# Filler matmuls on the tensor engine around the opening norm statistics and the first block of modulation sums

A Trainium2 kernel in Tile, reviewed for correctness before it was run.

## The reference

~~~python
import jax, jax.numpy as jnp
from jax import lax
import numpy as np
D_MODEL = 2048
BATCH = 1
SEQ = 256
DEPTH = 2
CTX_LEN = 256
GRID_W = 64
Q_BLOCK = 128
ROPE_THETA = 10000.0
EPS = 1e-6
GQA_HEADS = 8
GQA_KV_HEADS = 2
GQA_GROUP = GQA_HEADS // GQA_KV_HEADS
GQA_HEAD_DIM = 128
GQA_WIDTH = GQA_HEADS * GQA_HEAD_DIM
MLA_HEADS = 8
MLA_NOPE_DIM = 128
MLA_ROPE_DIM = 64
MLA_QK_DIM = MLA_NOPE_DIM + MLA_ROPE_DIM
MLA_V_DIM = 128
MLA_Q_RANK = 512
MLA_KV_RANK = 512
MLA_WIDTH = MLA_HEADS * MLA_V_DIM
D_MIX = GQA_WIDTH + MLA_WIDTH
IN_SIZES = (GQA_WIDTH, GQA_KV_HEADS * GQA_HEAD_DIM, GQA_KV_HEADS * GQA_HEAD_DIM, GQA_WIDTH,
            MLA_Q_RANK, MLA_KV_RANK, MLA_ROPE_DIM, MLA_WIDTH)
D_IN = GQA_WIDTH + 2 * GQA_KV_HEADS * GQA_HEAD_DIM + GQA_WIDTH + MLA_Q_RANK + MLA_KV_RANK + MLA_ROPE_DIM + MLA_WIDTH
kernel_name = "hybrid_gqa_mla_prefix_dit"
def rms_norm(x, g):
    xf = x.astype(jnp.float32)
    y = xf * lax.rsqrt(jnp.mean(xf * xf, axis=-1, keepdims=True) + EPS)
    return (y * g.astype(jnp.float32)).astype(x.dtype)
def axial_rope_tables(n_tokens, rot_dim, dtype):
    rows = n_tokens // GRID_W
    row = jnp.repeat(jnp.arange(rows, dtype=jnp.float32), GRID_W)
    col = jnp.tile(jnp.arange(GRID_W, dtype=jnp.float32), rows)
    n_freq = rot_dim // 4
    inv = ROPE_THETA ** (-jnp.arange(n_freq, dtype=jnp.float32) / n_freq)
    ang = jnp.concatenate([row[:, None] * inv[None], col[:, None] * inv[None]], axis=-1)
    return jnp.cos(ang).astype(dtype), jnp.sin(ang).astype(dtype)
def apply_rope(x, tables):
    cos, sin = tables
    cos, sin = cos[None, :, None, :], sin[None, :, None, :]
    x1, x2 = jnp.split(x, 2, axis=-1)
    return jnp.concatenate([x1 * cos - x2 * sin, x2 * cos + x1 * sin], axis=-1)
def block_attention(q, k, v):
    B, Sq, Hk, G, Dk = q.shape
    nb = Sq // Q_BLOCK
    scale = Dk ** -0.5
    qb = q.reshape(B, nb, Q_BLOCK, Hk, G, Dk).swapaxes(0, 1)
    def one_block(qblk):
        s = jnp.einsum('bqhgd,bshd->bhgqs', qblk, k).astype(jnp.float32) * scale
        p = jax.nn.softmax(s, axis=-1).astype(v.dtype)
        return jnp.einsum('bhgqs,bshd->bqhgd', p, v)
    o = lax.map(one_block, qb)
    return o.swapaxes(0, 1).reshape(B, Sq, Hk * G * v.shape[-1])
def mixer_inputs(h, w_in, q_gain, k_gain, cq_gain, ckv_gain, w_uq, w_ukv, rope_gqa, rope_mla):
    B, S, _ = h.shape
    p = h @ w_in
    offsets = [int(o) for o in np.cumsum(IN_SIZES)[:-1]]
    q, k, v, g_gqa, cq, ckv, kr, g_mla = jnp.split(p, offsets, axis=-1)
    q = rms_norm(q.reshape(B, S, GQA_HEADS, GQA_HEAD_DIM), q_gain)
    k = rms_norm(k.reshape(B, S, GQA_KV_HEADS, GQA_HEAD_DIM), k_gain)
    v = v.reshape(B, S, GQA_KV_HEADS, GQA_HEAD_DIM)
    qm = (rms_norm(cq, cq_gain) @ w_uq).reshape(B, S, MLA_HEADS, MLA_QK_DIM)
    q_nope, q_rope = qm[..., :MLA_NOPE_DIM], qm[..., MLA_NOPE_DIM:]
    kvm = (rms_norm(ckv, ckv_gain) @ w_ukv).reshape(B, S, MLA_HEADS, MLA_NOPE_DIM + MLA_V_DIM)
    k_nope, v_mla = kvm[..., :MLA_NOPE_DIM], kvm[..., MLA_NOPE_DIM:]
    kr = kr.reshape(B, S, 1, MLA_ROPE_DIM)
    if rope_gqa is not None:
        q = apply_rope(q, rope_gqa)
        k = apply_rope(k, rope_gqa)
        q_rope = apply_rope(q_rope, rope_mla)
        kr = apply_rope(kr, rope_mla)
    q = q.reshape(B, S, GQA_KV_HEADS, GQA_GROUP, GQA_HEAD_DIM)
    q_mla = jnp.concatenate([q_nope, q_rope], axis=-1)[:, :, :, None, :]
    k_mla = jnp.concatenate([k_nope, jnp.broadcast_to(kr, (B, S, MLA_HEADS, MLA_ROPE_DIM))], axis=-1)
    return (q, k, v, g_gqa), (q_mla, k_mla, v_mla, g_mla)
def merge_groups(o_gqa, g_gqa, o_mla, g_mla, w_out):
    y = jnp.concatenate([o_gqa * jax.nn.silu(g_gqa), o_mla * jax.nn.silu(g_mla)], axis=-1)
    return y @ w_out
def setup_inputs(seed: int = 0) -> dict:
    key = jax.random.key(seed)
    ks = jax.random.split(key, 16)
    f = jnp.float32
    nrm = lambda k, shape, s: jax.random.normal(k, shape, f) * s
    return {
        "x": nrm(ks[0], (BATCH, SEQ, D_MODEL), 1.0),
        "c": nrm(ks[1], (BATCH, D_MODEL), 1.0),
        "ctx": nrm(ks[2], (BATCH, CTX_LEN, D_MODEL), 1.0),
        "c_ctx": nrm(ks[3], (D_MODEL,), 1.0),
        "w_ada": nrm(ks[4], (DEPTH, D_MODEL, 3 * D_MODEL), 0.5 * D_MODEL ** -0.5),
        "b_ada": nrm(ks[5], (DEPTH, 3 * D_MODEL), 0.01),
        "norm_g": 1.0 + nrm(ks[6], (DEPTH, D_MODEL), 0.02),
        "w_in": nrm(ks[7], (DEPTH, D_MODEL, D_IN), D_MODEL ** -0.5),
        "q_gain": 1.0 + nrm(ks[8], (DEPTH, GQA_HEAD_DIM), 0.02),
        "k_gain": 1.0 + nrm(ks[9], (DEPTH, GQA_HEAD_DIM), 0.02),
        "cq_gain": 1.0 + nrm(ks[10], (DEPTH, MLA_Q_RANK), 0.02),
        "ckv_gain": 1.0 + nrm(ks[11], (DEPTH, MLA_KV_RANK), 0.02),
        "w_uq": nrm(ks[12], (DEPTH, MLA_Q_RANK, MLA_HEADS * MLA_QK_DIM), MLA_Q_RANK ** -0.5),
        "w_ukv": nrm(ks[13], (DEPTH, MLA_KV_RANK, MLA_HEADS * (MLA_NOPE_DIM + MLA_V_DIM)), MLA_KV_RANK ** -0.5),
        "w_out": nrm(ks[14], (DEPTH, D_MIX, D_MODEL), D_MIX ** -0.5),
        "final_g": 1.0 + nrm(ks[15], (D_MODEL,), 0.02),
    }
def reference(x, c, ctx, c_ctx, w_ada, b_ada, norm_g, w_in, q_gain, k_gain, cq_gain, ckv_gain,
              w_uq, w_ukv, w_out, final_g):
    n_tok = x.shape[1]
    ROWS = n_tok // GRID_W
    rope_gqa = axial_rope_tables(ROWS * GRID_W, GQA_HEAD_DIM, x.dtype)
    rope_mla = axial_rope_tables(ROWS * GRID_W, MLA_ROPE_DIM, x.dtype)
    xc = ctx
    sc = jax.nn.silu(c)
    sc_ctx = jax.nn.silu(c_ctx)
    for l in range(DEPTH):
        shift, scale, gate = jnp.split(sc @ w_ada[l] + b_ada[l], 3, axis=-1)
        shift_c, scale_c, gate_c = jnp.split(sc_ctx @ w_ada[l] + b_ada[l], 3, axis=-1)
        h_lat = rms_norm(x, norm_g[l]) * (1.0 + scale[:, None]) + shift[:, None]
        h_ctx = rms_norm(xc, norm_g[l]) * (1.0 + scale_c) + shift_c
        lat_a, lat_b = mixer_inputs(h_lat, w_in[l], q_gain[l], k_gain[l], cq_gain[l], ckv_gain[l],
                                    w_uq[l], w_ukv[l], rope_gqa, rope_mla)
        ctx_a, ctx_b = mixer_inputs(h_ctx, w_in[l], q_gain[l], k_gain[l], cq_gain[l], ckv_gain[l],
                                    w_uq[l], w_ukv[l], None, None)
        o_a = block_attention(lat_a[0], jnp.concatenate([ctx_a[1], lat_a[1]], axis=1),
                              jnp.concatenate([ctx_a[2], lat_a[2]], axis=1))
        o_b = block_attention(lat_b[0], jnp.concatenate([ctx_b[1], lat_b[1]], axis=1),
                              jnp.concatenate([ctx_b[2], lat_b[2]], axis=1))
        x = x + gate[:, None] * merge_groups(o_a, lat_a[3], o_b, lat_b[3], w_out[l])
        if l < DEPTH - 1:
            oc_a = block_attention(ctx_a[0], ctx_a[1], ctx_a[2])
            oc_b = block_attention(ctx_b[0], ctx_b[1], ctx_b[2])
            xc = xc + gate_c * merge_groups(oc_a, ctx_a[3], oc_b, ctx_b[3], w_out[l])
    return rms_norm(x, final_g)
_drawn_inputs = setup_inputs
def setup_inputs(seed=0):
    import zlib
    import numpy as np
    out = dict(_drawn_inputs(seed))
    spreads = {}
    factors = {'ctx': 3.851,
     'b_ada': 8.0,
     'norm_g': 8.0,
     'q_gain': 8.0,
     'k_gain': 8.0,
     'cq_gain': 8.0,
     'ckv_gain': 8.0,
     'w_uq': 3.664,
     'final_g': 2.746}
    for name, (base, spread) in spreads.items():
        noise = np.random.default_rng([zlib.crc32(name.encode()), seed]).standard_normal(out[name].shape)
        drawn = base * np.exp(spread * noise) if base else spread * noise
        out[name] = __import__('jax').numpy.asarray(drawn.astype(out[name].dtype))
    for name, factor in factors.items():
        out[name] = (out[name] * factor).astype(out[name].dtype)
    return out
~~~

## The kernel before

This version passed the check below.

Parts that the change does not touch are left out, as marked.

~~~python
from contextlib import ExitStack, nullcontext
from itertools import islice
import numpy as np
import concourse.bass as bass
import concourse.tile as tile
from concourse import mybir
F32 = mybir.dt.float32
F32R = mybir.dt.float32r
BF16 = mybir.dt.bfloat16
AF = mybir.ActivationFunctionType
ALU = mybir.AluOpType
AX = mybir.AxisListType
PSUM = bass.MemoryType.PSUM
DRAM = bass.MemoryType.DRAM
P = 128
D = 2048
KT = D // P
DEPTH = 2
EPS = 1e-6
LAT, CTX = (0, 1), (2, 3)
ALL = (0, 1, 2, 3)
C_KV, C_Q, C_GA, C_CQ, C_CKV, C_GM = 1024, 0, 1536, 2560, 3072, 3648
K_ID, K_SEL, K_MC, K_MS, K_N = 0, 128, 132, 260, 388
V_QG, V_KG, V_NG, V_BSH, V_BSC, V_BG, V_N = 0, 128, 256, 272, 288, 304, 320
NB_BLK, NB_RAW, NB_HI, NB_LO, NB_RAD = 14, 4, 3, 2, 3
NB_PT, NB_P, NB_TMP = 2, 3, 4
NB_ACC, NB_ATT = 4, 4
FILL = (1, 0, 1, 0, 1, 1, 1, 0)
POOL_LO = 5
NG = 2
BG_LATER = 1500
BGS, BG0, BG1, BG3, BG2 = 5.0, 1.3, 1.1, 0.5, 0.4
TCKW = {"schedule_with_timeline_sim": True}
def fr(ap):
    return ap.bitcast(F32)
class Net:
    def __init__(self, ctx, tc, a):
        self.tc, self.nc, self.a = tc, tc.nc, a
        ep = lambda name, **kw: ctx.enter_context(tc.tile_pool(name=name, **kw))
# ... lines 40 to 51 left out
        self.nlo = self.nw = 0
        self.start, self.hold = True, False
        self.ra = self.order = None
    def nm(self, s):
        self.n += 1
        return f"{s}_{self.n}"
    def blk(self, s, dt=F32):
        return self.bp.tile([P, 2048], dt, tag="blk", name=self.nm(s))
    def tmp(self, s="tmp"):
        return self.tp.tile([P, 512], F32, tag="tmp", name=self.nm(s), bufs=NB_TMP)
    def sm(self, *shape):
        n = int(np.prod(shape))
        t = self.sp.tile([P, 16], F32, tag="sm", name=self.nm("sm"))[:, :n]
        if len(shape) == 2:
            t = t.rearrange("p (a b) -> p a b", a=shape[0])
        return t
    def bank(self, tag):
        bufs = {"acc": NB_ACC, "att": NB_ATT}[tag]
        return self.ps.tile([P, 512], F32, tag=tag, name=self.nm(tag), bufs=bufs)
    def raw(self, src, k, w, tag="raw"):
        t = self.wp.tile([P, 1024], F32, tag=tag, name=self.nm(tag), bufs=NB_RAW if tag == "raw" else NB_RAD)
        v = t[:, : k * w].rearrange("p (k n) -> p k n", k=k)
        after = self.ra if self.start else self.last if tag == "rad" else None
        with self.tc.issue_after(after.ins) if after else nullcontext():
            i = self.nc.sync.dma_start(out=v, in_=src.rearrange("(k p) n -> p k n", p=P))
        if tag == "raw":
            self.last = i
        return t, v
    def behind(self, on=True):
        return self.tc.issue_after(self.last.ins) if on else nullcontext()
    def wtile(self, src, k, w):
        nc = self.nc
        self.nw += 1
        t = self.raw(src, k, w, "rad" if self.start and self.nw % 3 == 0 else "raw")[0][:, : k * w]
        h = self.wp.tile([P, 1024], F32R, tag="hi", name=self.nm("hi"))[:, : k * w]
        lo = self.wp.tile([P, 1024], F32R, tag="lo", name=self.nm("lo"), bufs=NB_LO)[:, : k * w]
        self.nlo += 1
        e = nc.gpsimd if POOL_LO and self.nlo % POOL_LO == 0 else nc.vector
        n = k * w
        nc.scalar.copy(h, t)
        for c in (slice(0, n // 2), slice(n // 2, n)):
            e.tensor_tensor(out=lo[:, c], in0=t[:, c], in1=fr(h[:, c]), op=ALU.subtract)
        self.bg_due += self.bg_rate
        while self.bg and self.bg_due >= 1.0 and not self.hold:
            self.bg_due -= 1.0
            self.bg_step()
        if not self.bg:
            self.bg_due = 0.0
        v = lambda z: z.rearrange("p (k n) -> p k n", k=k)
        return v(h), v(lo)
    def bg_step(self):
        while self.bg:
            try:
                next(self.bg[0])
                return
            except StopIteration:
                self.bg.pop(0)
    def bg_flush(self, n=0):
        while len(self.bg) > n:
            self.bg_step()
    def mm3(self, out, lhs, rhs, first, last):
        (ah, al), (bh, bl) = lhs, rhs
        mm = self.nc.tensor.matmul
        mm(out, lhsT=ah, rhs=bh, start=first, stop=False)
        mm(out, lhsT=al, rhs=bh, start=False, stop=False)
        return mm(out, lhsT=ah, rhs=bl, start=False, stop=last)
    def split(self, hi, lo, src):
        self.nc.scalar.copy(hi, src)
        self.nc.vector.tensor_tensor(out=lo, in0=src, in1=fr(hi), op=ALU.subtract)
    def rsqrt(self, out, ss, n, d):
        shape = list(ss.shape)
        t = self.sm(*shape[1:])
        self.nc.gpsimd.tensor_scalar(out=t, in0=ss, scalar1=d / n, scalar2=EPS * d, op0=ALU.mult, op1=ALU.add)
        h = self.nhalf[:, : int(np.prod(shape[1:]))]
        if len(shape) == 3:
            h = h.rearrange("p (a b) -> p a b", a=shape[1])
        self.nc.gpsimd.tensor_tensor(out=out, in0=t, in1=h, op=ALU.pow)
    def setup(self):
        nc, a = self.nc, self.a
        cv = self.cp.tile([P, KT, 2], F32, name="cv")
        nc.sync.dma_start(out=cv, in_=a["cv"])
        self.nhalf = self.cp.tile([P, 16], F32, name="nhalf")
        nc.gpsimd.memset(self.nhalf, -0.5)
        self.ones = self.cp.tile([P, P], F32, name="ones")
        nc.gpsimd.memset(self.ones, 1.0)
        self.scp = self.cp.tile([P, KT, 34], F32, name="scp")
        nc.gpsimd.memset(self.scp, 0.0)
        nc.scalar.activation(self.scp[:, :, 2:4], cv, AF.Silu)
    def spread_c(self):
        nc = self.nc
        cr = self.tmp("cr")[: 2 * KT, :P]
        nc.sync.dma_start(out=cr, in_=self.a["cr"].rearrange("v (k p) -> (v k) p", p=P))
        nc.scalar.activation(cr, cr, AF.Silu)
        self.sc_d = self.dp.tile([2, D], F32, name="sc_d")
        nc.sync.dma_start(out=self.sc_d.rearrange("v (k p) -> (v k) p", p=P), in_=cr)
    def constants(self):
        nc, a = self.nc, self.a
        k = self.cp.tile([P, K_N], F32, name="k")
        nc.sync.dma_start(out=k, in_=a["consts"])
        self.ident = k[:, K_ID : K_ID + P]
        self.sel = k[:, K_SEL : K_SEL + 4]
        r4 = lambda o, w: k[:, o : o + 2 * w].rearrange("p (t c) -> p t c", t=2)
        self.cos_m, self.sin_m = r4(K_MC, 64), r4(K_MS, 64)
        self.vec, self.mod, self.gate_d = [], [], []
        for l in range(DEPTH):
            self.vec.append(self.cp.tile([P, V_N], F32, name=f"vec{l}"))
            self.mod.append([self.cp.tile([P, KT, 2], F32, name=f"mod{l}{j}") for j in range(2)])
            self.gate_d.append(self.dp.tile([2, D], F32, name=f"gate_d{l}"))
        self.y_d = [self.dp.tile([P, 4, 512], F32, name=f"y_d{c}") for c in range(2)]
        self.xres = self.dp.tile([2 * P, D], F32, name="xres")
    def ada_store(self, l, kind, f, c0):
        nc = self.nc
        k0, n = c0 // P, f.shape[1]
        wide = lambda o: self.vec[l][:, o + k0 : o + k0 + n].unsqueeze(2).broadcast_to([P, n, 2])
        out = self.mod[l][kind][:, k0 : k0 + n, :]
        nc.vector.tensor_tensor(out=out, in0=f, in1=wide(V_BSC if kind else V_BSH), op=ALU.add)
        if kind:
            nc.vector.scalar_tensor_tensor(out=out, in0=out, scalar=1.0, in1=wide(V_NG), op0=ALU.add, op1=ALU.mult)
    def ada_pe(self, l, c0, w, ahead=False):
        nc = self.nc
        n = 2048 // w
        at = [(kind, m) for kind in (1, 0) for m in range(0, KT, n)]
        def load(kind, m):
            r = self.blk("ra").rearrange("p (k n) -> p k n", k=n)
            wa = self.a["w_ada0"][m * P : (m + n) * P, kind * D + c0 : kind * D + c0 + w]
            self.ra = nc.sync.dma_start(out=r, in_=wa.rearrange("(k p) n -> p k n", p=P))
            return r
        runs = [at[i : i + 2] for i in range(0, len(at), 2)]
        rs = {}
        if ahead:
            rs = {z: load(*z) for z in at}
            yield
        ps = self.bank("att")[:, :w]
        for run in runs:
            if not ahead:
                rs = {z: load(*z) for z in run}
            for j, (kind, m) in enumerate(run[::-1]):
                for i in range(n):
                    g = i % 4
                    o = 2 if kind else 0
                    with self.after(None if c0 else self.order), self.tc.high_priority():
                        nc.tensor.matmul(
                            ps[32 * g : 32 * g + 32, :],
                            lhsT=self.scp[:, m + i, o : o + 32],
                            rhs=rs[kind, m][:, i, :],
                            start=run is runs[0] and j == 0 and i < 4,
                            stop=run is runs[-1] and j == 1 and i >= n - 4,
                        )
            if run is not runs[-1]:
                yield
        part = self.tmp("part")[:, :w]
        nc.scalar.copy(part, ps)
        n = w // P
        f = self.bank("att")[:, : 4 * n].rearrange("p (k v) -> p k v", k=n)
        for i in range(n):
            nc.tensor.matmul(f[:, i, :], lhsT=part[:, i * P : (i + 1) * P], rhs=self.sel, start=True, stop=True)
        for kind in (1, 0):
            o = 0 if kind else 2
            self.ada_store(l, kind, f[:, :, o : o + 2], c0)
        yield
    def cb_tile(self):
        return self.tp.tile([P, 2, 1024], F32, tag="cb", name=self.nm("cb"), bufs=2)
    def ada_half(self, half, work):
        nc = self.nc
        hs = slice(half * 1024, half * 1024 + 1024)
        if half not in self.cb:
            self.cb[half] = self.cb_tile()
            with self.behind():
                nc.sync.dma_start(out=self.cb[half], in_=self.sc_d[:, hs].partition_broadcast(P))
        cb = self.cb[half]
        for l, kind, vs in work:
            if (l, kind) not in self.sums:
                self.sums[l, kind] = [self.cp.tile([P, KT, len(vs)], F32, name=self.nm("as"), tag=f"as{kind}{h}") for h in range(2)]
            out = self.sums[l, kind][half]
            r0 = (0 if l == 0 else D + kind * D)
            for k in range(KT):
                r = self.raw(self.a["w_adaT"][r0 + k * P : r0 + (k + 1) * P, hs], 1, 1024, "rad")[1][:, 0, :]
                for v in vs:
                    o = out[:, k, v : v + 1]
                    for i in range(NG):
                        cs = slice(i * 1024 // NG, (i + 1) * 1024 // NG)
                        junk = self.tp.tile([P, 1024 // NG], BF16, tag="junk", name=self.nm("junk"), bufs=1)
                        with self.tc.high_priority(offset=-BG_LATER):
                            nc.vector.tensor_tensor_reduce(
                                out=junk, in0=r[:, cs], in1=cb[:, v, cs], scale=1.0, scalar=o if i else 0.0, op0=ALU.mult, op1=ALU.add, accum_out=o
                            )
                yield
    def ada_done(self, l, kind):
        nc = self.nc
        s0, s1 = self.sums[l, kind]
        nv = s0.shape[2]
        nc.vector.tensor_tensor(out=s0, in0=s0, in1=s1, op=ALU.add)
        if kind < 2:
            self.ada_store(l, kind, s0, 0)
            return
        g = self.tmp("g")[:, : nv * KT].rearrange("p (v k) -> p v k", v=nv)
        b = self.vec[l][:, V_BG : V_BG + KT].unsqueeze(1).broadcast_to([P, nv, KT])
        nc.vector.tensor_tensor(out=g, in0=s0.rearrange("p k v -> p v k"), in1=b, op=ALU.add)
        ps = self.bank("att")[: nv * KT, :P]
        nc.tensor.transpose(ps, g.rearrange("p v k -> p (v k)"), self.ident)
        o = self.tmp("gr")[: nv * KT, :P]
        nc.vector.tensor_copy(o, ps)
        nc.sync.dma_start(out=self.gate_d[l].rearrange("v (k p) -> (v k) p", p=P)[: nv * KT, :], in_=o)
    def ada_rest(self):
        b, m = (0, 1), [(1, 1, (0, 1)), (1, 0, (0, 1))]
        yield from self.ada_half(0, [(0, 2, b)])
        yield from self.ada_half(1, [(0, 2, b)])
        self.ada_done(0, 2)
        with self.behind():
            self.nc.sync.dma_start(out=self.vec[1], in_=self.a["vecs"][1])
        yield from self.ada_half(1, m)
        yield from self.ada_half(0, m)
        self.ada_done(1, 1)
        self.ada_done(1, 0)
        self.ada_l1 = True
        yield from self.ada_half(0, [(1, 2, (0,))])
        yield from self.ada_half(1, [(1, 2, (0,))])
        self.ada_done(1, 2)
    def ssq(self, x, out):
        for i in range(4):
            self.ssq1(x[:, i * 512 : (i + 1) * 512], out[:, i : i + 1])
    def ssq1(self, x, out):
        self.nc.scalar.activation(self.tmp("junk"), x, AF.Square, accum_out=out)
    def xnorm(self, x, ss4):
        nc = self.nc
        ss, r = self.sm(1), self.sm(1)
        nc.vector.tensor_reduce(out=ss, in_=ss4, axis=AX.X, op=ALU.add)
        self.rsqrt(r, ss, D, 1.0)
        nc.vector.tensor_scalar(out=x, in0=x, scalar1=r, scalar2=None, op0=ALU.mult)
    def stream(self):
        nc = self.nc
        fs = [self.v4t(self.blk("xT")) for _ in range(4)]
        b = self.bank("acc")
        for i in range(0, KT, 2):
            f = fs[i // 4][:, i % 4 : i % 4 + 2, :]
            nc.sync.dma_start(out=f, in_=self.a["xT"][i * P : (i + 2) * P, :].rearrange("(k p) t -> p k t", p=P))
            t = [self.tmp("sq") for _ in range(2)]
            for k in range(2):
                nc.scalar.activation(t[k], f[:, k, :], AF.Square)
            nc.vector.tensor_tensor(out=t[0], in0=t[0], in1=t[1], op=ALU.add)
            for j in ALL:
                ts = slice(j * P, j * P + P)
                nc.tensor.matmul(b[:, ts], lhsT=t[0][:, ts], rhs=self.ones, start=i == 0 and j == 0, stop=i == KT - 2 and j == 3)
        ss, r = self.sm(4), self.sm(4)
        nc.vector.tensor_copy(ss, b[:, ::P])
        self.rsqrt(r, ss, D, 1.0)
        wide = lambda z, a: z.unsqueeze(a).broadcast_to([P, 4, P])
        d = self.tmp("d")
        nc.vector.tensor_tensor(out=d.rearrange("p (t c) -> p t c", t=4), in0=wide(self.ident, 1), in1=wide(r, 2), op=ALU.mult)
        b = self.bank("acc")
        self.order = nc.tensor.matmul(b, lhsT=self.ones, rhs=d, start=True, stop=True)
        rb = self.cp.tile([P, 512], F32, name="rb")
        nc.scalar.copy(rb, b)
        return fs, rb
    def mod_T(self, k0, n, s, f, rb):
        nc = self.nc
        hi, lo = self.hT[k0 // 4]
        cs = slice(s * 256, s * 256 + 256)
        for k in range(k0, k0 + n):
            shift, scale = (self.mod[0][j][:, k, s : s + 1] for j in range(2))
            x, h, l = (z[:, k % 4, cs] for z in (f, hi, lo))
            nc.vector.scalar_tensor_tensor(out=x, in0=x, scalar=scale, in1=rb[:, cs], op0=ALU.mult, op1=ALU.mult)
            nc.scalar.activation(h, x, AF.Identity, bias=shift)
            nc.vector.scalar_tensor_tensor(out=l, in0=x, scalar=shift, in1=fr(h), op0=ALU.add, op1=ALU.subtract)
    def mod_part(self, l, k0, s, src, f):
        hi, lo = self.hT[k0 // 4]
        cs = slice(s * 256, s * 256 + 256)
        n = src.shape[1]
        for i in range(n):
            shift, scale = (self.mod[l][j][:, k0 + i, s : s + 1] for j in range(2))
            if i == 0:
                self.nc.vector.tensor_scalar(out=f[:, i, :], in0=src[:, i, :], scalar1=scale, scalar2=shift, op0=ALU.mult, op1=ALU.add)
            else:
                self.nc.scalar.activation(f[:, i, :], src[:, i, :], AF.Identity, bias=shift, scale=scale)
        j = k0 % 4
        self.split(hi[:, j : j + n, cs], lo[:, j : j + n, cs], f)
    def xT_pair(self, k0, xs):
        b = self.bank("att").rearrange("p (k t) -> p k t", k=2)
        for k in range(2):
            for t in range(2):
                self.nc.tensor.transpose(b[:, k, t * P : (t + 1) * P], xs[t][:, (k0 + k) * P : (k0 + k + 1) * P], self.ident)
        return b
    def norm_stream(self, l, s, xs):
        for k0 in range(0, KT, 2):
            b = self.xT_pair(k0, xs)
            self.mod_part(l, k0, s, b, self.tp.tile([P, 2, 256], F32, tag="p", name=self.nm("f"), bufs=NB_P))
    def h(self, kt, c):
        hi, lo = self.hT[kt // 4]
        return hi[:, kt % 4, c], lo[:, kt % 4, c]
    def proj_tok(self, l, c0, w, kts, ts, evac):
        wi = self.a["w_in"][l]
        banks = {}
        kts = list(kts)
        n = min(2, len(kts))
        for i in range(0, len(kts), n):
            k0 = kts[i]
            wh, wl = self.wtile(wi[k0 * P : (k0 + n) * P, c0 : c0 + w], n, w)
            for t in ts:
                if i == 0:
                    banks[t] = self.bank("acc")
                for k in range(n):
                    self.mm3(
                        banks[t][:, :w],
                        self.h(k0 + k, slice(t * P, t * P + P)),
                        (wh[:, k, :], wl[:, k, :]),
                        i == 0 and k == 0,
                        i == len(kts) - n and k == n - 1,
                    )
                if i == len(kts) - n:
                    evac(t, banks[t][:, :w])
    def proj_feat(self, l, c0, n, kts, out, mode, silu):
        nc = self.nc
        wi = self.a["w_in"][l]
        banks = [self.bank("acc") for _ in range(4)]
        kts = list(kts)
        m = min(2, len(kts))
        for k0 in kts[::m]:
            wh, wl = self.wtile(wi[k0 * P : (k0 + m) * P, c0 : c0 + 512], m, 512)
            for f in range(4):
                fs = slice(f * P, f * P + P)
                for k in range(m):
                    self.mm3(
                        banks[f][:, :n],
                        (wh[:, k, fs], wl[:, k, fs]),
                        self.h(k0 + k, slice(0, n)),
                        k0 == kts[0] and k == 0,
                        k0 == kts[-m] and k == m - 1,
                    )
                if k0 == kts[-m]:
                    self.evac_into(lambda f: out[:, f, :n], mode)(f, banks[f][:, :n])
        if silu:
            nc.scalar.activation(out[:, :, :n], out[:, :, :n], AF.Silu)
    def evac_into(self, dst, mode):
        nc = self.nc
        def f(t, ps):
            o = dst(t)
            if mode == "add":
                nc.vector.tensor_tensor(out=o, in0=ps, in1=o, op=ALU.add)
            elif t % 2:
                nc.scalar.copy(o, ps)
            else:
                nc.vector.tensor_copy(o, ps)
        return f
    def rope(self, x, heads, half, cos, sin, out):
        nc = self.nc
        n = heads * 2 * half
        ta, tb = self.tmp("ra")[:, :n], self.tmp("rb")[:, :n]
        v = lambda z: z.rearrange("p (h w c) -> p h w c", h=heads, w=2)
        bc = lambda z: z.unsqueeze(1).broadcast_to([P, heads, 2 * half])
        nc.vector.tensor_tensor(out=ta.rearrange("p (h c) -> p h c", h=heads), in0=x.rearrange("p (h c) -> p h c", h=heads), in1=bc(cos), op=ALU.mult)
        for w in range(2):
            nc.vector.tensor_tensor(
                out=v(tb)[:, :, w, :],
                in0=v(x)[:, :, 1 - w, :],
                in1=sin[:, w * half : (w + 1) * half].unsqueeze(1).broadcast_to([P, heads, half]),
                op=ALU.mult,
            )
        if out is not None:
            nc.gpsimd.tensor_tensor(out=out, in0=ta, in1=tb, op=ALU.add)
        return ta, tb
    def tables(self, l):
        nc = self.nc
        out = []
        cs = self.tmp("cs").rearrange("p (t c) -> p t c", t=4)
        nc.sync.dma_start(out=cs, in_=self.a["rope"])
        for o in (V_QG, V_KG):
            g = self.vec[l][:, o : o + P]
            gc = self.cp.tile([P, 2, P], F32, name=self.nm("gc"), tag=f"gc{o}")
            gs = self.cp.tile([P, 2, P], F32, name=self.nm("gs"), tag=f"gs{o}")
            nc.gpsimd.tensor_tensor(out=gc, in0=cs[:, 0:2, :], in1=g.unsqueeze(1).broadcast_to([P, 2, P]), op=ALU.mult)
            for w in range(2):
                nc.gpsimd.tensor_tensor(
                    out=gs[:, :, w * 64 : w * 64 + 64],
                    in0=cs[:, 2:4, w * 64 : w * 64 + 64],
                    in1=g[:, (1 - w) * 64 : (2 - w) * 64].unsqueeze(1).broadcast_to([P, 2, 64]),
                    op=ALU.mult,
                )
            out.append((gc, gs, g))
        return out
    def head_ss(self, x, heads, out, n, d):
        nc = self.nc
        t = self.tmp("sq")[:, : heads * P]
        ss = self.sm(heads)
        nc.scalar.activation(t, x, AF.Square)
        nc.vector.tensor_reduce(out=ss, in_=t.rearrange("p (h c) -> p h c", h=heads), axis=AX.X, op=ALU.add)
        self.rsqrt(out, ss, n, d)
    def gain_rope(self, x, heads, t, tab):
        gc, gs, g = tab
        if t in LAT:
            self.rope(x, heads, 64, gc[:, t, :], gs[:, t, :], x)
        else:
            v = x.rearrange("p (h c) -> p h c", h=heads)
            self.nc.gpsimd.tensor_tensor(out=v, in0=v, in1=g.unsqueeze(1).broadcast_to([P, heads, P]), op=ALU.mult)
    def transposed(self, x, n, hi, lo):
        b = self.bank("att")[:, : n * P].rearrange("p (n t) -> p n t", n=n)
        for i in range(n):
            self.nc.tensor.transpose(b[:, i, :], x[:, i * P : (i + 1) * P], self.ident)
        self.split(hi, lo, b)
    def post_q(self, acc, c, t, qT):
        x = acc[:, t, :]
        self.head_ss(x, 4, self.scq[:, t, 4 * c : 4 * c + 4], P, float(P))
        self.gain_rope(x, 4, t, self.tab[0])
        ts = slice(t * P, t * P + P)
        self.transposed(x, 4, qT[0][:, :, ts], qT[1][:, :, ts])
    def post_kv(self, acc, t):
        nc = self.nc
        x = acc[:, t, 0:256]
        r = self.sm(2)
        self.head_ss(x, 2, r, P, 1.0)
        v = x.rearrange("p (h c) -> p h c", h=2)
# ... lines 462 to 476 left out
    def post_ckv(self, acc, kr, t, ckvT):
# ... lines 478 to 485 left out
        if t in LAT:
            parts = self.rope(kr[:, t, :], 1, 32, self.cos_m[:, t, :], self.sin_m[:, t, :], None)
        b = self.bank("att")[:, :P]
        nc.tensor.transpose(b, self.twice(parts, 0, 1), self.ident)
        kr_hi, kr_lh = self.krT[:, 0, ts], self.krT[:, 1, ts]
        nc.scalar.copy(kr_hi[0:64], b[0:64])
        nc.scalar.copy(kr_lh[64:128], b[64:128])
        nc.vector.tensor_tensor(out=kr_lh[0:64], in0=b[0:64], in1=fr(kr_hi[0:64]), op=ALU.subtract)
    def softmax(self, s, score, sc):
# ... lines 495 to 499 left out
        for j in range(2):
            if s == 0 or j == 0:
                b = self.bank("att")
                t = self.tp.tile([P, 512], F32, tag="p", name=self.nm("p"), bufs=NB_P)
            c = slice(0, 512) if s == 0 else slice(j * nk, j * nk + nk)
# ... lines 505 to 507 left out
            for i, (q, k) in enumerate(score):
                self.order = nc.tensor.matmul(banks[j], lhsT=q[:, qs], rhs=k[:, ks], start=i == 0, stop=i == len(score) - 1)
        groups = ((0,), (1,)) if s == 0 else ((0, 1),)
        for js in groups:
# ... lines 512 to 521 left out
    def mix(self, s, pr, vh, y):
# ... lines 523 to 525 left out
        for i in range(0, len(kts), 2):
            b = self.bank("att").rearrange("p (k t) -> p k t", k=2)
            for k in range(2):
                for j in range(2):
                    nc.tensor.transpose(b[:, k, j * P : (j + 1) * P], pr[j][:, (i + k) * P : (i + k + 1) * P], self.ident)
            pt = [self.tp.tile([P, 2, 256], F32R, tag=f"pt{z}", name=self.nm("pt"), bufs=NB_PT) for z in range(2)]
            self.split(pt[0], pt[1], b)
            pts += [(pt[0][:, k, :], pt[1][:, k, :]) for k in range(2)]
        o = self.bank("acc" if self.fill else "att")[:, :256]
        for i, kt in enumerate(kts):
            self.order = self.mm3(o, vh(kt), pts[i], i == 0, i == len(kts) - 1)
        yo = y[:, s * 256 : s * 256 + 256]
        nc.vector.tensor_tensor(out=yo, in0=o, in1=yo, op=ALU.mult)
    def attend(self, units, fill=None, prev=None, last=True):
        step = lambda: next(fill, None) if fill else None
        self.fill = fill and not last
        for i, u in enumerate(units + [None] * last):
            cur = (u, self.softmax(*u[:3])) if u else None
# ... lines 544 to 563 left out
    def twice(self, parts, h0, n):
        x = self.tmp("tw")[:, : n * P]
        v = x.rearrange("p (h w c) -> p h w c", h=n, w=2)
        ins = [z[:, h0 * 64 : (h0 + n) * 64].rearrange("p (h c) -> p h c", h=n).unsqueeze(2).broadcast_to([P, n, 2, 64]) for z in parts]
        if len(ins) == 2:
            self.nc.gpsimd.tensor_tensor(out=v, in0=ins[0], in1=ins[1], op=ALU.add)
        else:
            self.nc.vector.tensor_copy(v, ins[0])
        return x
    def post_qr(self, t, ps):
# ... lines 574 to 578 left out
        for g in range(2):
            x = self.twice(parts, 4 * g, 4)
            b = self.bank("att").rearrange("p (h t) -> p h t", h=4)
            for i in range(4):
                nc.tensor.transpose(b[:, i, :], x[:, i * P : (i + 1) * P], self.ident)
            o = self.qrT[g][:, :, ts]
            nc.scalar.copy(o, b)
            nc.vector.tensor_tensor(out=o[64:128], in0=b[64:128], in1=fr(o[64:128]), op=ALU.subtract)
    def mla_qr(self, l, ts):
        wq = self.a["w_uq"][l]
        banks = {}
        for k0 in (0, 2):
            wh, wl = self.wtile(wq[k0 * P : (k0 + 2) * P, 1024:1536], 2, 512)
            for t in ts:
                if k0 == 0:
                    banks[t] = self.bank("acc")
                for k in range(2):
                    cs = slice(t * P, t * P + P)
                    self.mm3(
                        banks[t],
                        (self.cqT[0][:, k0 + k, cs], self.cqT[1][:, k0 + k, cs]),
                        (wh[:, k, :], wl[:, k, :]),
                        k0 == 0 and k == 0,
                        k0 == 2 and k == 1,
                    )
        for t in ts:
            self.post_qr(t, banks[t])
    def mla_pair(self, l, p, nq):
# ... lines 607 to 612 left out
        def steps():
            for w, src, dst, n in ((wkv, self.ckvT, kn, 512), (wq, self.cqT, qn, nq)):
                wh, wl = self.wtile(w[:, cs], 4, 256)
                for h in range(2):
                    b = self.bank("acc")[:, :n]
                    hs = slice(h * P, h * P + P)
                    with self.after(self.order):
                        for k in range(4):
                            self.mm3(b, (wh[:, k, hs], wl[:, k, hs]), (src[0][:, k, :n], src[1][:, k, :n]), k == 0, k == 3)
# ... lines 622 to 624 left out
            for t in range(0, 4, 2):
                b = self.bank("acc").rearrange("p (t c) -> p t c", t=2)
                with self.after(self.order):
                    for j in range(2):
                        ts = slice((t + j) * P, (t + j + 1) * P)
# ... lines 630 to 634 left out
    def after(self, i):
        return self.tc.issue_after(i.ins) if i else nullcontext()
    def mla_heads(self, p, kvq, g, streams, *fill):
        kn, vm, qn = kvq
# ... lines 639 to 664 left out
    def out_steps(self, l, c, heads, ys, ts, xs, done=None, apart=False):
# ... lines 666 to 677 left out
        for h0, t in order:
# ... lines 679 to 681 left out
            if h0 == heads[0]:
                banks[t] = self.bank("acc")
            tsl = slice(t * P, t * P + P)
            with self.after(last):
                for k in range(2):
                    h = h0 + k
                    yh, yl = ys[h // 4]
                    mm = self.mm3(
                        banks[t],
                        (yh[:, h % 4, tsl], yl[:, h % 4, tsl]),
# ... lines 692 to 695 left out
            if h0 == h0s[-1]:
                last = mm if apart else None
                o = self.tmp("go")
                xc = xs[t][:, c * 512 : (c + 1) * 512]
                nc.vector.tensor_tensor(out=o, in0=banks[t], in1=gates[t // 2], op=ALU.mult)
                e = nc.vector if l == 1 and c == 3 else nc.gpsimd
                e.tensor_tensor(out=xc, in0=xc, in1=o, op=ALU.add)
                if done:
# ... lines 704 to 706 left out
    def layer_common(self, l):
        nc = self.nc
        self.tab = self.tables(l)
        self.scq = self.cp.tile([P, 4, 8], F32, name=self.nm("scq"), tag="scq")
        self.scm = self.cp.tile([P, 4], F32, name=self.nm("scm"), tag="scm")
# ... lines 712 to 725 left out
    def new_krT(self):
        self.krT = self.cp.tile([P, 2, 512], F32R, name=self.nm("krT"), tag="krT")
        self.nc.gpsimd.memset(fr(self.krT[64:128, 0, :]), 0.0)
    def layer0(self):
# ... lines 730 to 749 left out
        kr = self.cp.tile([P, 4, 64], F32, name="kr0", tag="kr")
        def run(name, kts, mode, post=None):
# ... lines 752 to 765 left out
            elif name == "g0":
                self.proj_feat(l, C_GA, 512, kts, dst, mode, KT - 1 in kts)
            else:
                c0 = {"kv": C_KV, "q0": C_Q, "q1": C_Q + 512, "cq": C_CQ}[name]
                e = self.evac_into(whole, mode)
                def ev(t, ps):
                    e(t, ps)
                    if post:
                        post(t)
                self.proj_tok(l, c0, 512, kts, ALL, ev)
        for p, nxt, bg in zip(parts, parts[1:], bgs[1:]):
            self.bg += bg
# ... lines 778 to 780 left out
            self.bg_rate = BGS
            todo = True
            for j in ("kv", "q0", "q1", "g0"):
                self.hold = ahead and j in ("kv", "q0")
                run(j, p, "add" if p[0] else "copy")
                if ahead and j == "q0":
                    next(bg[0])
                if todo and not self.bg:
                    modulated(nxt)
                    todo = False
# ... lines 791 to 802 left out
        def gate(i):
# ... lines 804 to 807 left out
            gs[i] = self.v4t(self.blk("g"))
            c0 = C_GA + 512 * i if i < 2 else C_GM + 512 * (i - 2)
            self.proj_feat(l, c0, 512, range(KT), gs[i], "copy", True)
        for c in range(2):
            qT = self.pairT("qT")
# ... lines 813 to 816 left out
        gate(2)
        full = range(KT)
        self.lat_gain(l, 0)
        cq = acc["cq"] = self.v4t(self.blk("cq"))
# ... lines 821 to 875 left out
    def layer1(self):
# ... lines 877 to 880 left out
        kr = self.cp.tile([P, 4, 64], F32, name="kr1", tag="kr")
# ... lines 882 to 884 left out
        self.new_krT()
        full = range(KT)
        self.lat_gain(l, 1)
        for ts in (CTX, LAT):
# ... lines 889 to 903 left out
        def gate(i):
            if i % 2 == 0:
                gs[i], gs[i + 1] = self.pairT("g", 256, F32)
            c0 = C_GA + 512 * i if i < 2 else C_GM + 512 * (i - 2)
            self.proj_feat(l, c0, 256, full, gs[i], "copy", True)
        for c in range(2):
            qT = self.pairT("qT", 256)
# ... lines 911 to 973 left out
def build(tc, a):
    with ExitStack() as ctx:
        net = Net(ctx, tc, a)
        net.setup()
        net.layer0()
        net.layer1()
def _rope(n, dim):
    rows = n // 64
    row = np.repeat(np.arange(rows, dtype=np.float32), 64)
    col = np.tile(np.arange(64, dtype=np.float32), rows)
# ... lines 984 to 1000 left out
def layout(x, c, ctx, c_ctx, w_ada, b_ada, norm_g, w_in, q_gain, k_gain, cq_gain, ckv_gain, w_uq, w_ukv, w_out, final_g):
    A = lambda z: np.asarray(z)
    fm = lambda z: A(z).reshape(DEPTH, KT, P).transpose(0, 2, 1)
    rep = lambda z: np.broadcast_to(A(z)[:, None, :], (DEPTH, P, A(z).shape[-1]))
    b = A(b_ada).reshape(DEPTH, 3, D)
# ... lines 1006 to 1008 left out
    r = {
# ... lines 1010 to 1012 left out
        "xT": np.concatenate([A(x)[0], A(ctx)[0]], axis=0).T,
        "cv": np.stack([A(c)[0].reshape(KT, P), A(c_ctx).reshape(KT, P)], axis=-1).transpose(1, 0, 2),
        "consts": consts,
        "vecs": np.concatenate([rep(q_gain), rep(k_gain), fm(norm_g), fm(b[:, 0]), fm(b[:, 1]), fm(b[:, 2])], axis=-1),
# ... lines 1017 to 1027 left out
def declare(nc, arrays):
    a = {k: nc.dram_tensor(f"in_{k}", v.shape, mybir.dt.from_np(v.dtype), kind="ExternalInput").ap() for k, v in arrays.items()}
    a["out"] = nc.dram_tensor("out_0", (256, D), F32, kind="ExternalOutput").ap()
    return a
def kernel(**inputs):
# ... lines 1033 to 1036 left out
    a = declare(nc, arrays)
    with tile.TileContext(nc, **TCKW) as tc:
        build(tc, a)
    r = run_bass_kernel_spmd(nc, [{f"in_{k}": v for k, v in arrays.items()}], core_ids=[0])
    return r.results[0]["out_0"].reshape(1, 256, D)
~~~

## The change

The change keeps the tensor engine busy across two waits near the start of the kernel, so that its clock does not fall back. A new helper, `keep_warm`, takes a spare PSUM bank and issues six 128x128 matmuls of the ones tile at high priority, queued behind a given matmul. It is called in `stream` after the last sum-of-squares matmul, and in `ada_pe` for the first column block after the matmuls that fold the partial sums. The filler results are discarded and the arithmetic of the kernel is unchanged.

~~~diff
--- before.py
+++ after.py
@@ -203,9 +203,11 @@
         nc.scalar.copy(part, ps)
         n = w // P
         f = self.bank("att")[:, : 4 * n].rearrange("p (k v) -> p k v", k=n)
         for i in range(n):
-            nc.tensor.matmul(f[:, i, :], lhsT=part[:, i * P : (i + 1) * P], rhs=self.sel, start=True, stop=True)
+            mm = nc.tensor.matmul(f[:, i, :], lhsT=part[:, i * P : (i + 1) * P], rhs=self.sel, start=True, stop=True)
+        if c0 == 0:
+            self.keep_warm(mm, 6)
         for kind in (1, 0):
             o = 0 if kind else 2
             self.ada_store(l, kind, f[:, :, o : o + 2], c0)
         yield
@@ -290,9 +292,10 @@
                 nc.scalar.activation(t[k], f[:, k, :], AF.Square)
             nc.vector.tensor_tensor(out=t[0], in0=t[0], in1=t[1], op=ALU.add)
             for j in ALL:
                 ts = slice(j * P, j * P + P)
-                nc.tensor.matmul(b[:, ts], lhsT=t[0][:, ts], rhs=self.ones, start=i == 0 and j == 0, stop=i == KT - 2 and j == 3)
+                mm = nc.tensor.matmul(b[:, ts], lhsT=t[0][:, ts], rhs=self.ones, start=i == 0 and j == 0, stop=i == KT - 2 and j == 3)
+        self.keep_warm(mm, 6)
         ss, r = self.sm(4), self.sm(4)
         nc.vector.tensor_copy(ss, b[:, ::P])
         self.rsqrt(r, ss, D, 1.0)
         wide = lambda z, a: z.unsqueeze(a).broadcast_to([P, 4, P])
@@ -302,8 +305,13 @@
         self.order = nc.tensor.matmul(b, lhsT=self.ones, rhs=d, start=True, stop=True)
         rb = self.cp.tile([P, 512], F32, name="rb")
         nc.scalar.copy(rb, b)
         return fs, rb
+    def keep_warm(self, mm, n):
+        b = self.bank("att")[:, :P]
+        with self.tc.issue_after(mm.ins), self.tc.high_priority():
+            for _ in range(n):
+                self.nc.tensor.matmul(b, lhsT=self.ones, rhs=self.ones, start=True, stop=True)
     def mod_T(self, k0, n, s, f, rb):
         nc = self.nc
         hi, lo = self.hT[k0 // 4]
         cs = slice(s * 256, s * 256 + 256)
~~~

## The check

The check is the build for the chip, then a run in the instruction-level simulator with its race detector on. The run must end, and the outputs must be finite and agree with the reference within bounds. The ways it can end:

A. it passes
B. a data race: two accesses to the same memory (SBUF, PSUM or DRAM) that nothing orders, a PSUM bank conflict among them
C. a semaphore race: a wait that different increments can meet, or an increment or clear that is not ordered with a wait and can change what the wait sees
D. deadlock or hang: instructions wait on each other for ever, whether the build finds the cycle, the simulator stops, or the run times out
E. NaN or inf turns up in an output or on the way
F. wrong values: finite, but they differ from the reference by more than the check allows
G. a read of memory that was never written or still holds another tile's data, or an access out of bounds
H. the build refuses the kernel: no space, an operand or instruction that the hardware rules do not allow, or a check of the builder such as low-precision accumulation
I. the chip stops the program with an error

## The review, before the run

**Filler output.** `keep_warm` writes only `b = self.bank("att")[:, :P]`, a fresh tile of one PSUM bank. Nothing reads it. Its six matmuls are its only accessors, so its release depends on PE work alone. Every visible later user of an `att` tile begins with a PE matmul or transpose, so the slot passes from PE to PE, and matmuls complete in program order. No other engine touches the filler bank while it is live, so a bank conflict has no second party.

**Accumulation bits.** `start=True` clears written-bits over the whole bank. PSUM tiles are padded to a bank, and `acc` and `att` with four buffers each make exactly eight banks. The filler therefore shares no bank with the open accumulations in `stream`'s `b` (an `acc` tile), `ps` or `f`. In `stream` the call follows the whole loop, so `mm` is the matmul with `i == KT - 2` and `j == 3`, the one that closes the group. In `ada_pe` it follows the matmuls into `f`, which are single start/stop matmuls.

**Inputs.** `self.ones` is a persistent tile filled by `nc.gpsimd.memset(self.ones, 1.0)` in `setup`, which `build` calls before `layer0`. The tile dependency orders the filler after that memset. Both operands are F32 [128,128], the output is F32 with 128 columns, and the existing matmuls in `stream` already use `self.ones` on either side. Each filler result is 128.0, which is finite.

**Slots.** This is the doubtful place. In `ada_pe` for `c0 == 0` the `att` tiles in code order are `ps`, `f` and the filler. `ps` is last read by `nc.scalar.copy(part, ps)`, before `f` is written. At the filler, `f` is still live because `ada_store` reads it afterwards.

That is two live tiles in code order. Even if `stream`'s filler and `ps` had not been released, the count would be four, which equals `NB_ATT`. If the filler did have to wait for `f`, the reads in `ada_store` need only `f` and the vector constants, never the filler, so the wait ends.

In `stream` the working banks are `acc`, so the filler adds one `att` tile that frees itself. Other open `att` tiles there could only come from an `ada_pe` generator that has already started. Their earlier writes do not depend on this filler.

**Ordering edges.** `self.tc.issue_after(mm.ins)` points at a matmul earlier in the code that needs nothing of the filler, so here it cannot close a cycle. No explicit edge makes anything issue after the filler: `self.order` is still set by the `rb` matmul, and `keep_warm` does not assign it. Stacking an issue-after context with `high_priority()` is already done in `ada_pe`, and `.ins` is already taken from matmul results through `self.after(self.order)`. High priority may shift the schedule, but the tiles of a tag still receive slots in code order. The earliest unscheduled instruction in code order therefore keeps its slot and its dependencies.

**Python level.** `mm` is bound on every path because `n = w // P` is at least one for block widths of 128 or more, and `KT` is 16. `mm` shadows nothing used in either function. In `keep_warm`, `n` is the count and `b` is local. `stream`'s own `b` stays the `acc` bank read by `nc.vector.tensor_copy(ss, b[:, ::P])`.

**Numerics, time and space.** No existing operand or operation changed. The visible code adds twelve small matmuls if the first block runs once; `ada_pe` reads only `w_ada0`. No SBUF tile or explicit semaphore is added, and Tile generates the waits.

**Least trust.** The extra `att` bank in `ada_pe`, taken between the writes and the reads of `f`, deserves the least, together with the part of `layer0` that drives the generator and is not shown. The slot count above closes it unless the hidden code holds several other `att` banks open at that point. Layer 0 has barely started there, so that is unlikely.

Chances: A 93%, B 1%, C 0.5%, D 2.5%, E 0.3%, F 0.7%, G 0.5%, H 1.3%, I 0.2%.

Forecast: A

## The result

The version passed the check. It also gave the right result on a Trainium2 chip.

## Which parts matter

Each of these was run through the same check:

- the change without its part at lines 207 to 207 (from `nc.tensor.matmul(f[:, i, :], lhsT=part[:, i * P : (i + 1) * P], rhs=se`) of the kernel before: passed the check
- the change without its part at lines 294 to 294 (from `nc.tensor.matmul(b[:, ts], lhsT=t[0][:, ts], rhs=self.ones, start=i ==`) of the kernel before: passed the check

## Why

The change adds work whose result is dropped, so the places to look for harm are the bank and slot it takes, its operands, the accumulation bits and the ordering edges. Each is taken up below.

**Accumulation bits.** The filler uses `start=True`. The Trainium skill's PSUM page says such a matmul clears the written-bits of the whole 2 KiB bank on the quadrants it writes, even if it writes only part of the columns. The filler has a bank of its own, from `b = self.bank("att")[:, :P]`, and PSUM tiles are padded to a bank. The `stream` sum lives in an `acc` tile, and `NB_ACC, NB_ATT = 4, 4` fills the eight banks with no sharing.

The slip that would hurt is to aim the filler at `stream`'s own `b` inside the loop over `i`. Its `start=True` would clear the bank's bits: on a chip, with the output on the first 128 columns, later matmuls would add onto 128.0 there and overwrite the partial sums in the other three blocks, and the norm sums would be finite and wrong. Placed after the loop but still on that `b`, it would put 128.0 over the first 128 columns before `nc.vector.tensor_copy(ss, b[:, ::P])` reads them. Both are not run.

**Slots.** In `ada_pe` the `att` tiles in code order are `ps`, `f`, then the filler. `ps` ends at `nc.scalar.copy(part, ps)`, which comes before `f` is written. `f` is held until `ada_store` has read it.

So the filler needs one slot beside `f`, out of four. Even if it had to wait for `f`, the holder could still finish, because `ada_store` reads `f`, the `vec` values and its own output, and never the filler. In `stream` the other banks are `acc`, and the filler takes one `att` slot that its own last matmul frees.

**Operands.** Both are `self.ones`, written by `nc.gpsimd.memset(self.ones, 1.0)` in `setup`, which `build` calls before `layer0`. Tile orders the first use after the memset. A ones tile left unwritten would have been a fault in the norm matmuls that already used it, as well as in the filler.

**Ordering.** `self.tc.issue_after(mm.ins)` names a matmul already traced, so the edge runs forward. `keep_warm` does not assign `self.order`, so no existing matmul is queued behind the filler by an explicit edge. Priority can move the filler in the schedule, but the slot and dependency rules still hold.

**What the runs decide.** The whole change passed, and so did the change without the part at line 207 and the change without the part at line 294. Neither call needs the other for correctness. With both present, the extra `att` tiles fit the real driver in `layer0`, including its lines that are left out.

**What they do not settle.** No timing is shown, so whether six matmuls keep the clock up is open. How many `att` slots were free at each filler is not shown either; a pass shows that each filler got one in the end, not whether it waited.

## On a chip

The check counts a PSUM bank conflict among its races, and the version passed it. On a chip, the Trainium skill's PSUM page says, such a collision raises an error and can return wrong data. The stated result agrees with the check: the version gave the right result on a Trainium2 chip. Whether the filler matmuls keep the tensor engine's clock from falling back rests on nothing shown.

## The review in hindsight

The forecast was A, and it was right. The deciding step was to list every accessor of the new tile: "Nothing reads it. Its six matmuls are its only accessors". That left four ways to do harm, and the review answered each from the code: the separate `att` bank, the memset of `ones`, the slot count against `NB_ATT`, and the backward-pointing `issue_after`. It left the slot count conditional on the hidden part of `layer0`.

It also tested the worst case for the slot, asking whether the holder `f` could finish without the filler, instead of relying on the count alone. That argument extends to other `att` tiles that hidden code may hold open, as long as their release needs nothing that must come after the filler, whether through data, the slot order of the tag or the tensor engine's queue.

One step was thinner than the rest. "No other engine touches the filler bank while it is live" covers the filler's life and its hand-over to the next user. It does not name the hand-over from a previous holder, if the slot has one, whose last reader may be on another engine, as `nc.scalar.copy(part, ps)` is for `ps`. Tile's release of the slot would order such a read before the filler's first write, so the conclusion stands.

## What to carry to other kernels

When a change adds instructions whose results are thrown away, check what they occupy: the bank they write, the bits their `start=True` clears, the slot they hold and the edges that tie them to other work. Give such matmuls a bank that holds no open sum, since on trn2 a starting matmul clears written-bits over the whole bank in the quadrants it writes, and columns that hold no result still to be read. For the slot, ask whether every present holder can finish without the new instruction and without anything that must follow it, such as a later tile of the same tag; if one cannot, the wait may lock. A correctness pass says nothing about whether the filler bought any time.
